# A change to a kernel

A Trainium2 kernel in raw Bass. Each change is traced through the code before it is run; then its result is given, and at the end why.

## The inputs

From the reference program:

~~~python
D_MODEL = 1024
BATCH = 1
SEQ = 512
DEPTH = 2
GRID_W = 64
CTX_LEN = 256
MLA_HEADS = 8
MLA_NOPE = 64
MLA_ROPE = 32
MLA_QK = MLA_NOPE + MLA_ROPE
MLA_V = 64
MLA_Q_RANK = 768
MLA_KV_RANK = 256
MLA_WIDTH = MLA_HEADS * MLA_V
MLA_SCALE = 1.0 / math.sqrt(MLA_QK)
NA_HEADS = 4
NA_HEAD_DIM = 64
NA_WIDTH = NA_HEADS * NA_HEAD_DIM
NA_WIN_R = 8
NA_WIN_C = 16
NA_SCALE = 1.0 / math.sqrt(NA_HEAD_DIM)
POOL_WINDOWS = (2, 4, 8, 16)
POOL_GROUPS = 4
POOL_GROUP_DIM = 64
POOL_WIDTH = POOL_GROUPS * POOL_GROUP_DIM
MIX_WIDTH = MLA_WIDTH + NA_WIDTH + POOL_WIDTH
IN_COLS = MLA_Q_RANK + MLA_KV_RANK + MLA_ROPE + 3 * NA_WIDTH + POOL_WIDTH
D_FF = 2816
N_MOD = 9
ROPE_BASE = 10000.0
Q_BLOCK = 128
EPS = 1e-6
kernel_name = "hybrid_mla_natten_pool_macaron_dit"
_drawn_inputs = setup_inputs
def setup_inputs(seed: int = 0) -> dict:
    key = jax.random.key(seed)
    ks = jax.random.split(key, 24)
    f32 = jnp.float32
    L = DEPTH
    def nrm(k, shape, s):
        return jax.random.normal(k, shape, f32) * s
    return {
        "x": nrm(ks[0], (BATCH, SEQ, D_MODEL), 1.0),
        "c": nrm(ks[1], (BATCH, D_MODEL), 1.0),
        "ctx": nrm(ks[2], (BATCH, CTX_LEN, D_MODEL), 1.0),
        "c_ctx": nrm(ks[3], (D_MODEL,), 1.0),
        "w_mod": nrm(ks[4], (L, D_MODEL, N_MOD * D_MODEL), 0.5 * D_MODEL ** -0.5),
        "b_mod": nrm(ks[5], (L, N_MOD * D_MODEL), 0.02),
        "w_ffn_gate": nrm(ks[6], (L, 2, D_MODEL, D_FF), D_MODEL ** -0.5),
        "w_ffn_up": nrm(ks[7], (L, 2, D_MODEL, D_FF), D_MODEL ** -0.5),
        "w_ffn_down": nrm(ks[8], (L, 2, D_FF, D_MODEL), D_FF ** -0.5),
        "w_in": nrm(ks[9], (L, D_MODEL, IN_COLS), D_MODEL ** -0.5),
        "g_cq": 1.0 + nrm(ks[10], (L, MLA_Q_RANK), 0.05),
        "w_q_up": nrm(ks[11], (L, MLA_Q_RANK, MLA_HEADS * MLA_QK), MLA_Q_RANK ** -0.5),
        "g_ckv": 1.0 + nrm(ks[12], (L, MLA_KV_RANK), 0.05),
        "w_kv_up": nrm(ks[13], (L, MLA_KV_RANK, MLA_HEADS * (MLA_NOPE + MLA_V)), MLA_KV_RANK ** -0.5),
        "g_mla_q": 1.0 + nrm(ks[14], (L, MLA_QK), 0.05),
        "g_mla_k": 1.0 + nrm(ks[15], (L, MLA_QK), 0.05),
        "g_na_q": 1.0 + nrm(ks[16], (L, NA_HEAD_DIM), 0.05),
        "g_na_k": 1.0 + nrm(ks[17], (L, NA_HEAD_DIM), 0.05),
        "na_rpb": nrm(ks[18], (L, NA_HEADS, 2 * NA_WIN_R - 1, 2 * NA_WIN_C - 1), 0.1),
        "w_pool": nrm(ks[19], (L, POOL_GROUPS, POOL_GROUP_DIM, POOL_GROUP_DIM), POOL_GROUP_DIM ** -0.5),
        "pool_scale": 1.0 + nrm(ks[20], (L, POOL_WIDTH), 0.05),
        "w_out": nrm(ks[21], (L, MIX_WIDTH, D_MODEL), MIX_WIDTH ** -0.5),
    }
def setup_inputs(seed=0):
    import zlib
    import numpy as np
    out = dict(_drawn_inputs(seed))
    spreads = {}
    factors = {'ctx': 3.042,
     'g_cq': 8.0,
     'g_ckv': 8.0,
     'g_mla_q': 8.0,
     'g_mla_k': 8.0,
     'g_na_q': 8.0,
     'g_na_k': 8.0,
     'na_rpb': 25.055,
     'pool_scale': 5.949}
    for name, (base, spread) in spreads.items():
        noise = np.random.default_rng([zlib.crc32(name.encode()), seed]).standard_normal(out[name].shape)
        drawn = base * np.exp(spread * noise) if base else spread * noise
        out[name] = __import__('jax').numpy.asarray(drawn.astype(out[name].dtype))
    for name, factor in factors.items():
        out[name] = (out[name] * factor).astype(out[name].dtype)
    return out
~~~

## The kernel

This version passes the check below. Parts that the changes do not touch are left out, as marked.

~~~python
from contextlib import ExitStack
import numpy as np
import concourse.bass as bass
from concourse import mybir
F32 = mybir.dt.float32
F32R = mybir.dt.float32r
ALU = mybir.AluOpType
ACT = mybir.ActivationFunctionType
AX_X = mybir.AxisListType.X
P = 128
D_MODEL = 1024
KD = D_MODEL // P
SEQ, CTX = 512, 256
TOK = SEQ + CTX
PARTS = ((0, SEQ), (SEQ, TOK))
DEPTH = 2
GRID_W = 64
MLA_HEADS, NOPE, ROPE, V_DIM = 8, 64, 32, 64
QK = NOPE + ROPE
Q_RANK, KV_RANK = 768, 256
MLA_SCALE = QK ** -0.5
NA_HEADS, NA_DIM, WIN_R, WIN_C = 4, 64, 8, 16
# ... lines 23 to 34 left out
RPB_R, RPB_C = 2 * WIN_R - 1, 2 * WIN_C - 1
BIAS_SLOTS = RPB_R - 1
STATS = 6
V_BMOD, V_GCQ, V_GCKV, V_PSC, V_GQ, V_GK, V_GNQ, V_GNK, V_C = 0, 72, 78, 80, 82, 83, 84, 85, 86
# ... lines 39 to 59 left out
UNITS = [units_of(l) for l in range(DEPTH)]
# ... lines 61 to 65 left out
PIECES = [("qn", KD, 2560, NA_WIDTH, c * P, P) for c in range(2)] + [("kn", KD, 0, NA_WIDTH, c * P, P) for c in range(2)] + \
# ... lines 67 to 69 left out
T_P = len(MIX_ORDER)
T_WO = T_P + len(PIECES)
PIECE_OF = {"qn": (0, 2, 2560, NA_WIDTH, NA_WIDTH, KD), "kn": (2, 4, 0, NA_WIDTH, NA_WIDTH, KD),
# ... lines 73 to 106 left out
    def half(self, plus=0, times=1):
# ... lines 108 to 134 left out
def program(nc, x, c, ctx_in, c_ctx, w_mod, b_mod, w_gate, w_up, w_down, w_in, g_cq, w_q_up, g_ckv, w_kv_up,
            g_mla_q, g_mla_k, g_na_q, g_na_k, na_rpb, w_pool, pool_scale, w_out,
            k_ident, k_cos, k_sin, k_invcnt, out, na_bias):
    with ExitStack() as ctx:
        def sem(name):
            return ctx.enter_context(nc.semaphore(name))
        base = (nc.sbuf_base + 63) // 64 * 64
        place = {}
        def sb(name, shape, dt, at=None, off=0):
            nonlocal base
            size = int(np.prod(shape[1:])) * 4
            if at is None:
                start, base = base, base + (size + 31) // 32 * 32
            else:
                start = place[at][0] + off
                assert off + size <= place[at][1] + 0, (name, off, size, place[at])
            place[name] = (start, size)
            return nc.alloc_sbuf_tensor_at(name, shape, dt, offset=start)
        xT = sb("xT", [P, KD, TOK], F32)
        sb("wring", [P, 2 * HALF * P + 2 * WREG], F32)
# ... lines 155 to 168 left out
        sb("sarea", [P, 2 * HALF * TOK], F32)
        s_hi = sb("s_hi", [P, HALF, TOK], F32R, "sarea", 0)
        s_lo = sb("s_lo", [P, HALF, TOK], F32R, "sarea", HALF * TOK * 4)
        sb("scratch", [P, 4 * TOK], F32)
# ... lines 173 to 183 left out
        turned = sb("turned", [P, 2, MLA_HEADS // 2 * ROPE], F32, "harea", (KD * TOK + 3 * HALF_Q) * 4)
        k_st = sb("k_st", [P, 3, MLA_HEADS * QK], F32, "wring", hi_at + 2304 * 4)
        RQ, RK = Q_RANK // P, KV_RANK // P
        cq_hi = sb("cq_hi", [P, RQ, TOK], F32R, "sarea", 0)
        cq_lo = sb("cq_lo", [P, RQ, TOK], F32R, "sarea", RQ * TOK * 4)
        ck_at = 2 * RQ * TOK * 4
        ck_hi = sb("ck_hi", [P, RK, TOK], F32R, "sarea", ck_at)
        ck_lo = sb("ck_lo", [P, RK, TOK], F32R, "sarea", ck_at + RK * TOK * 4)
# ... lines 192 to 199 stand in the diff
        wo_first = sb("wo_first", [P, 2, KD * P], F32, "sarea", 8 * TOK * 4)
        pu = sb("pu", [P, POOLW], F32, "sarea", na_at)
        pool_lo = sb("pool_lo", [P, TOK], F32R, "sarea", na_at)
        ps = [sb(f"ps{i}", [P, POOLW], F32, "sarea", na_at + (i + 1) * POOLW * 4) for i in range(2)]
        inv_cnt = sb("inv_cnt", [P, POOLW], F32, "sarea", na_at + 3 * POOLW * 4)
        pool_hi = sb("pool_hi", [P, TOK], F32R, "sarea", na_at + 4 * POOLW * 4)
        pt_hi, pt_lo = (sb(n, [P, TOK // P, 4, P], F32R, "wring", 4 * i * TOK * 4) for i, n in enumerate(("pt_hi", "pt_lo")))
        prob = sb("prob", [P, 3, TOK], F32, "wring", 8 * TOK * 4)
        att_set = [[sb(n, [P, TOK], F32R, at, off * TOK * 4) for n, at, off in places]
                   for places in ((("qs_hi0", "sarea", 8), ("qs_lo0", "sarea", 9), ("ks_hi0", "sarea", 10),
# ... lines 210 to 216 stand in the diff
        nstat = sb("nstat", [P, 2, TOK // P], F32)
        cos_t = sb("cos_t", [P, SEQ // P, ROPE], F32)
        sin_t = sb("sin_t", [P, SEQ // P, ROPE], F32)
        gain_r = sb("gain_r", [P, DEPTH, 2, ROPE], F32)
        turn = sb("turn", [P, 2, 2, SEQ // P, ROPE], F32, "mod_raw", 2 * TOK * 4)
        kr_t = sb("kr_t", [P, TOK // P, ROPE], F32, "mod_acc", 0)
        kr_n = sb("kr_n", [P, TOK // P, ROPE], F32, "mod_acc", TOK // P * ROPE * 4)
        kr_tmp = sb("kr_tmp", [P, SEQ // P, ROPE], F32, "mod_acc", 2 * (TOK // P) * ROPE * 4)
        u_stat = sb("u_stat", [P, 2, 4, MLA_HEADS], F32)
        c_stat = sb("c_stat", [P, 7, 8], F32)
        stat = sb("stat", [P, STATS, 3], F32)
        ident = sb("ident", [P, P], F32)
# ... lines 229 to 238 left out
        pair = [ctx.enter_context(nc.psum_tensor(f"pair{i}", [P, 1024], F32)) for i in range(2)]
        pmid = ctx.enter_context(nc.psum_tensor("pmid", [P, 1024], F32))
        psum2 = ctx.enter_context(nc.psum_tensor("psum2", [P, 1024], F32))
        mod_row_ps = [x[0:2, a:a + MOD_GROUP * P] for x in (pmid, psum2) for a in (0, 512)]
        x_loaded, const_loaded = sem("x_loaded"), sem("const_loaded")
# ... lines 244 to 250 left out
        mod_loaded, mod_step, mod_summed, mod_pair_read = (
            sem(f"mod_{k}") for k in ("loaded", "step", "summed", "pair_read"))
        mod_first_loaded = [sem(f"mod_first_loaded{i}") for i in range(START_MOD // MOD_GROUP)]
        mod_done, mod_row_act, mod_row_dve = sem("mod_done"), sem("mod_row_act"), sem("mod_row_dve")
        mod_turned, mod_started = sem("mod_turned"), sem("mod_started")
        mv_ready = sem("mv_ready")
        gate_ready = sem("gate_ready")
        n_sq, n_acc, n_sum, n_std, n_rstd = (sem(f"n_{k}") for k in ("sq", "acc", "sum", "std", "rstd"))
        n_bc, n_t, n_hi, n_lo = (sem(f"n_{k}") for k in ("bc", "t", "hi", "lo"))
        s_hi_done = sem("s_hi_done")
        bias_neg, bias_filled, bias_stored = sem("bias_neg"), sem("bias_filled"), sem("bias_stored")
        table_loaded, turn_ready = sem("table_loaded"), sem("turn_ready")
        inv_loaded = sem("inv_loaded")
        pads_set, pool_step, pool_hi_done, pool_lo_done = (
            sem(n) for n in ("pads_set", "pool_step", "pool_hi_done", "pool_lo_done"))
        c_sq, c_added, c_hi, c_sum, c_read, c_root = (sem(f"c_{k}") for k in ("sq", "added", "hi", "sum", "read", "root"))
        u_sq, u_sum, u_std, u_rec, u_t = (sem(f"u_{k}") for k in ("sq", "sum", "std", "rec", "t"))
        k_summed, k_refined = sem("k_summed"), sem("k_refined")
        kr_out, kr_sq, kr_sum, kr_turn = (sem(f"kr_{k}") for k in ("out", "sq", "sum", "turn"))
        q_part, q_turned, k_staged = sem("q_part"), sem("q_turned"), sem("k_staged")
# ... lines 271 to 278 stand in the diff
        s_lo_done = sem("s_lo_done")
        out_staged, out_stored = sem("out_staged"), [sem("out_stored0"), sem("out_stored1")]
        def load(eng, t, src, dst):
            if not (t.stride == 0 and t.const < 2):
                eng.wait_ge(w_lo_done, t.n(-1))
            eng.dma_start(dst, src).then_inc(w_loaded[t.odd], 16)
        def split_hi(eng, t, w, done, raw=w_raw):
# ... lines 286 to 290 left out
            eng.activation(w_hi[:, t.odd, 0:w], raw[:, t.odd, 0:w], ACT.Copy).then_inc(w_hi_done, 1)
        def split_lo(eng, t, w, raw=w_raw):
# ... lines 293 to 295 left out
            eng.tensor_tensor(w_lo[:, t.odd, 0:w], raw[:, t.odd, 0:w], w_hi[:, t.odd, 0:w].bitcast(F32),
                              ALU.subtract).then_inc(w_lo_done, 1)
# ... lines 298 to 301 left out
        def products(eng, outs, chunks, rhs, cols, before_chunk=None):
# ... lines 303 to 306 left out
            for k in range(chunks):
                if before_chunk:
                    before_chunk(k)
                first, end = k == 0, k == chunks - 1
# ... lines 311 to 321 left out
        def wtile(t, per=P):
# ... lines 323 to 357 left out
        def norm_std(eng, q):
# ... lines 359 to 363 left out
            eng.activation(nstat[:, 0, 0:m], n["psum"][:, 0:m], ACT.Sqrt, bias=eps[:, 0:1],
                           scale=1.0 / (n["chunks"] * P)).then_inc(n_std, 1)
# ... lines 366 to 429 left out
        for l in range(DEPTH):
            for b in range(3):
# ... lines 432 to 434 left out
                add_norm(chunks=KD, w=w, src=lambda k, w=w: x_chunk(k, w), psum=psum2, mods=mv_count,
                         scale=lambda k, p: mv[:, 0, k, p:p + 1], shift=lambda k, p: mv[:, 1, k, p:p + 1],
# ... lines 437 to 673 left out
        def mo(l, kind, c=0):
# ... lines 675 to 714 left out
        def unit_product(eng, l, u):
            kind, g, t = UNITS[l][u]
            o = uo(l, u)
            _, p_end, off, pitch, n, chunks = PIECE_OF[unit_key(UNITS[l][u])]
# ... lines 719 to 721 left out
            for k in range(chunks):
                ah, al = hi[:, k, t * P:(t + 1) * P], lo[:, k, t * P:(t + 1) * P]
                for c in range(0, n, 512):
                    m = min(512, n - c)
                    at, dst = off + k * pitch + c, pair[o.odd][:, c:c + m]
# ... lines 727 to 800 left out
        def y_cols(l):
            return q_cols(l)
        def mix_tile_load(eng, l, n):
            t = Nth(0, 1, MIX_T0[l] + n)
            if n >= T_P:
                kind, chunks, _, _, c0, m = PIECES[n - T_P]
# ... lines 807 to 831 left out
        def wo_load(eng, l, t, raw=w_raw):
# ... lines 833 to 835 left out
        def mix_sp(eng, l):
# ... lines 837 to 844 left out
            nb = att_chunks(l)
            eng.wait_ge(ev_act, EV_ACT[l + 1])
            eng.wait_ge(ev_dve, EV_DVE[l + 1])
            eng.wait_ge(bias_stored, 16 * bias_dmas)
# ... lines 849 to 860 stand in the diff
        def piece_views(l, p):
            _, chunks, off, pitch, c0, m = PIECES[p]
            t = Nth(0, 1, MIX_T0[l] + T_P + p)
            hi, lo = (x[:, off:off + chunks * pitch].rearrange("p (k m) -> p k m", k=chunks)[:, :, c0:c0 + m]
                      for x in (reg_hi, reg_lo))
            return t, w_raw[:, t.odd, 0:chunks * m].rearrange("p (k m) -> p k m", k=chunks), hi, lo
        def piece_hi(eng, l, p):
            t, raw, hi, _ = piece_views(l, p)
# ... lines 869 to 872 left out
            eng.activation(hi, raw, ACT.Copy).then_inc(w_hi_done, 1)
        def piece_lo(eng, l, p):
            t, raw, hi, lo = piece_views(l, p)
            eng.wait_ge(w_hi_done, t.n(1))
            eng.tensor_tensor(lo, raw, hi.bitcast(F32), ALU.subtract).then_inc(w_lo_done, 1)
# ... lines 878 to 886 left out
        def unit_heads(kind, o):
            if kind == "kv":
                return pair[o.odd][:, :].rearrange("p (h d) -> p h d", d=NOPE + V_DIM)[:, :, 0:NOPE]
            d = QK if kind == "q" else NA_DIM
# ... lines 891 to 898 stand in the diff
            t0 = MIX_T0[l]
            x_norm_act(eng, X_NORM[l, 1])
            for n, (kind, c) in enumerate(MIX_ORDER):
                t, outs = Nth(0, 1, t0 + n), mix_outs(l, n)
                if MIX_ORDER[n + 1:] and MIX_ORDER[n + 1][0] == "wpool":
                    eng.wait_ge(pool_step, pool_steps(l, MIX_ORDER[n + 1][1] + 1))
                    for a, b, at in pool_parts(l):
                        eng.activation(pool_hi[:, a:b], ps[0][:, at:at + b - a], ACT.Copy)\
                           .then_inc(pool_hi_done, 2 // len(pool_parts(l)))
                if kind in ("cq", "ckv"):
                    o = outs[0]
                    i, added, w, acc_x, hi, _, gain = latent(l, kind, c)
                    eng.wait_ge(acc_done, o.n(1))
                    if c == 0:
                        eng.activation(acc_x[:, 0:w], pair[o.odd][:, 0:w], ACT.Square).then_inc(c_sq, 1)
                    else:
                        if added >= 2:
                            eng.wait_ge(c_added, added - 1)
                        eng.activation(sq[:, added % 2, 0:w], pair[o.odd][:, 0:w], ACT.Square).then_inc(c_sq, 1)
# ... lines 918 to 924 left out
            for s in range(len(units) + 2):
                if s < len(units):
                    (kind, g, t), o, nu = units[s], uo(l, s), NORMED[l][s]
                    eng.wait_ge(acc_done, o.n(1))
                    if kind == "vn":
                        eng.activation(kr_t[:, t, :], pair[o.odd][:, NA_WIDTH:VN_PITCH], ACT.Copy).then_inc(kr_out, 1)
# ... lines 931 to 933 left out
                    else:
                        if s == 0:
                            eng.wait_ge(c_added, 6 * (l + 1))
                        if nu >= 2:
                            eng.wait_ge(u_sum, nu - 1)
# ... lines 939 to 945 stand in the diff
                    dst, gain = (q_f, V_GQ) if kind == "q" else (k_f, V_GK)
                    for b in range(TURNS[kind]):
                        h = 4 * (g + b)
                        eng.wait_ge(u_t, TURN_AT[l][s - 2] + b + 1)
                        eng.activation(dst[0:QK, h:h + 4, t * P:(t + 1) * P],
                                       turn_bank(l, s - 2, b)[0:QK, :].rearrange("p (h t) -> p h t", h=4), ACT.Copy,
                                       scale=vecs[0:QK, l, gain:gain + 1]).then_inc(ev_act, 1)
                if s < len(units) and units[s][0] != "vn":
# ... lines 954 to 958 left out
                    bias = eps[:, 0:1]
                    if kind == "q":
                        eng.wait_ge(c_read, C_READS * l + 1)
                        bias = c_stat[:, 0, t:t + 1]
                    elif kind == "kv":
                        bias = 0.0
                    eng.activation(u_stat[:, nu % 2, 1, 0:heads], u_stat[:, nu % 2, 0, 0:heads], ACT.Sqrt, bias=bias,
                                   scale=1.0 / (NA_DIM if kind in ("qn", "kn") else QK)).then_inc(u_std, 1)
                if s == 2:
                    eng.wait_ge(c_read, C_READS * l + 2)
                    eng.activation(c_stat[:, 2, 0:6], c_stat[:, 1, 0:6], ACT.Sqrt).then_inc(c_root, 1)
# ... lines 970 to 973 left out
                if s < len(units) and units[s] == ("kv", 0, 3):
                    eng.wait_ge(ev_act, EV_ACT[l + 1] - 2 * (TOK // P))
                    attention_split_hi(eng, l, 0, slice(0, 1))
            eng.wait_ge(ev_act, EV_ACT[l + 1])
            attention_split_hi(eng, l, 0, slice(1, 2))
# ... lines 979 to 985 stand in the diff
            for a, b in ((0, 3), (3, 4)):
                for i in steps(eng, a, b):
# ... lines 988 to 996 left out
        def mix_dve(eng, l):
# ... lines 998 to 1043 left out
            for s in range(len(units) + 2):
# ... lines 1045 to 1059 left out
                if s >= 2 and units[s - 2][0] in ("qn", "kn"):
                    kind_e, _, t_e = units[s - 2]
                    at, gain = (0, V_GNQ) if kind_e == "qn" else (2, V_GNK)
# ... lines 1063 to 1080 left out
                if s < len(units) and kind != "vn":
# ... lines 1082 to 1086 left out
                    if kind == "kv":
                        done = 3 * (TOK // P * l + t)
                        tmp = u_stat[:, nu % 2, 3, :]
                        eng.scalar_tensor_tensor(tmp, rec, -0.5 / QK, rec, ALU.mult, ALU.mult).then_inc(k_refined, 1)
                        eng.wait_ge(k_refined, done + 1)
                        eng.tensor_tensor(tmp, tmp, u_stat[:, nu % 2, 0, :], ALU.mult).then_inc(k_refined, 1)
                        eng.wait_ge(k_refined, done + 2)
                        eng.scalar_tensor_tensor(rec, tmp, 1.5, rec, ALU.add, ALU.mult).then_inc(k_refined, 1)
# ... lines 1095 to 1098 left out
                    if kind in ("qn", "kn"):
                        eng.tensor_tensor(na_st[:, i % 3, :].rearrange("p (h d) -> p h d", d=NA_DIM), unit_heads(kind, o),
                                          spread(NA_DIM), ALU.mult).then_inc(acc_free[o.odd], 1)
                    elif kind == "q":
                        eng.tensor_tensor(q_st[:, i % 3, :].rearrange("p (h d) -> p h d", d=QK), unit_heads(kind, o),
                                          spread(QK), ALU.mult).then_inc(acc_free[o.odd], 1)
                    else:
                        st = k_st[:, t % 3, :].rearrange("p (h d) -> p h d", d=QK)
                        eng.tensor_tensor(st[:, :, 0:NOPE], unit_heads(kind, o), spread(NOPE), ALU.mult).then_inc(k_staged, 1)
                        eng.wait_ge(kr_turn, l + 1)
# ... lines 1109 to 1116 stand in the diff
            attention_dve(eng, l)
            w, cols = y_cols(l)[-1][1], y_cols(l)
            split_lo(eng, Nth(0, 1, t0 + T_WO), KD * P, wo_first)
            eng.wait_ge(y_hi_done, KD * (l + 1))
            eng.tensor_tensor(h_lo[:, 5, 0:w], y_src(5, w), h_hi[:, 5, 0:w].bitcast(F32), ALU.subtract)\
# ... lines 1122 to 1138 left out
        PARTS_TURNED = [0, 5 + 3 * 2 * (SEQ // P)]
# ... lines 1140 to 1156 left out
        def turn_keys(eng, l):
            n, part = SEQ // P, PARTS_TURNED[l]
# ... lines 1159 to 1171 left out
        def turn_queries(eng, l):
            heads, part, first = MLA_HEADS // 2, PARTS_TURNED[l] + 5, first_unit(l, "q")
            for u, (kind, g, t) in enumerate(UNITS[l]):
# ... lines 1175 to 1188 left out
                table = turn[:, 0, 1, t, :].rearrange("p (a h d) -> p a h d", a=2, h=2)
# ... lines 1190 to 1195 left out
        def mix_pool(eng, l):
            done = pool_steps(l, 0)
            for c in range(2):
                first = mo(l, "pool", 0).const if c == 0 else mo(l, "y", 1).const + 1
# ... lines 1200 to 1230 left out
        def att_chunks(l):
            return 12 if l < DEPTH - 1 else 8
        ATT_C0 = [0, 6 * 12]
        ATT_SPLITS = 21
        def chunk_info(l, c):
            pair_n, c = divmod(c, att_chunks(l))
            per = att_chunks(l) // 2
            j, q0 = c // per, (c % per) * P
            kind, i = ("mla", pair_n) if pair_n < 4 else ("na", pair_n - 4)
            return kind, i, j, q0, (PARTS if q0 < SEQ else PARTS[1:])
        def n_chunks(l):
            return 6 * att_chunks(l)
        def att_group(l, c):
            kind, i, j, q0, _ = chunk_info(l, c)
            return (2 * i + j, q0 == 0) if kind == "mla" else (MLA_HEADS + i, q0 == 0 and j == 0)
        def group_first(l, g):
            per = att_chunks(l) // 2
            return g * per if g < MLA_HEADS else (MLA_HEADS + 2 * (g - MLA_HEADS)) * per
        GROUPS = MLA_HEADS + 2
        def splits(g, w=TOK):
            qh, ql, kh, kl = att_set[g % 2]
            if g < MLA_HEADS:
                return 2 * g, [(q_f[0:QK, g, 0:w], qh[0:QK, 0:w], ql[0:QK, 0:w]), (k_f[0:QK, g, :], kh[0:QK, :], kl[0:QK, :])]
            i = g - MLA_HEADS
            out = [(na_f[:, i, 0:w], qh[:, 0:w], ql[:, 0:w]), (na_f[:, i + 2, :], kh[:, :], kl[:, :])]
# ... lines 1256 to 1276 stand in the diff
            w = y_cols(l)[-1][1]
            eng.activation(h_hi[:, k, 0:w], y_src(k, w), ACT.Copy).then_inc(y_hi_done, 1)
        def wait_if(eng, semaphore, value):
            if value > 0:
                eng.wait_ge(semaphore, value)
        def attention_pe(eng, l):
            c0, n = ATT_C0[l], n_chunks(l)
# ... lines 1284 to 1289 stand in the diff
                    g, new = att_group(l, s)
                    qh, ql, kh, kl = att_set[g % 2]
                    rows = slice(0, QK) if kind == "mla" else slice(j * NA_DIM, (j + 1) * NA_DIM)
# ... lines 1293 to 1317 stand in the diff
                    kind, i, j, q0, keys = chunk_info(l, 2 * b)
# ... lines 1319 to 1338 stand in the diff
            for src, hi, lo in splits(g, q_width(l))[1][which]:
                eng.activation(hi, src, ACT.Copy).then_inc(a_hi, 1)
        def attention_act(eng, l):
            c0, n = ATT_C0[l], n_chunks(l)
            eng.wait_ge(ev_dve, EV_DVE[l + 1])
            def split(g):
                attention_split_hi(eng, l, g)
# ... lines 1346 to 1378 stand in the diff
                        eng.wait_ge(a_s, c0 + s)
                        split(g + 1)
        def attention_pool(eng, l):
            n, w = n_chunks(l), y_cols(l)[-1][1]
            def split(g):
                first, operands = splits(g, w)
                for m, (src, hi, lo) in enumerate(operands):
                    if g == 0 and m == 1:
                        continue
                    eng.wait_ge(a_hi, ATT_SPLITS * l + first + m + 1)
                    eng.tensor_tensor(lo, src, hi.bitcast(F32), ALU.subtract).then_inc(a_lo, 1)
            split(0)
            for s in range(n):
# ... lines 1392 to 1394 left out
                for k in y_split_at(l, s):
                    eng.wait_ge(y_hi_done, KD * l + Y_ORDER.index(k) + 1)
                    eng.tensor_tensor(h_lo[:, k, 0:w], y_src(k, w), h_hi[:, k, 0:w].bitcast(F32), ALU.subtract)\
                       .then_inc(y_lo_done, 1)
        def attention_dve(eng, l):
            c0, n = ATT_C0[l], n_chunks(l)
            src, hi, lo = splits(0)[1][1]
# ... lines 1402 to 1444 stand in the diff
        bias_dmas = 2 * (DEPTH * NA_HEADS + WIN_C - 1)
        o_final = O_END
        block = ctx.enter_context(nc.Block())
        def first_mod_load(eng, n):
            cols = slice(n * MOD_GROUP * P, (n + 1) * MOD_GROUP * P)
# ... lines 1450 to 1452 left out
        def _(sp):
            sp.dma_start(ident[:, :], k_ident).then_inc(const_loaded, 16)
# ... lines 1455 to 1493 left out
        def _(pool):
# ... lines 1495 to 1506 left out
            table = na_rpb.rearrange("l h r c -> (l h) r c")
            heads = DEPTH * NA_HEADS
            for par in range(2):
                slots = slice(1 - par, 1 - par + BIAS_SLOTS)
                for lh in steps(pool, 0, heads):
                    first, n = WIN_C // 2, GRID_W - WIN_C + 1
                    at = windows[par, lh, first, 0, 0]
                    dst = bass.AP(at.tensor, at.offset, [[BIAS_SLOTS * GRID_W + 1, n], [GRID_W, BIAS_SLOTS], [1, WIN_C]])
# ... lines 1515 to 1526 left out
        def _(pe):
# ... lines 1528 to 1553 left out
            for tc in range(SEQ // P):
# ... lines 1555 to 1559 left out
                for k in range(KD):
                    last = pe.transpose(pair[o % 2][:, k * P:(k + 1) * P], xT[:, k, tc * P:(tc + 1) * P],
                                        ident[:, :])
                last.then_inc(acc_done, 1)
        @block.scalar
# ... lines 1565 to 1570 stand in the diff
            act.wait_ge(const_set, 2)
            for o in range(DEPTH, N_START):
                act.wait_ge(acc_free[o % 2], o // 2 + 1)
            for k in range(KD):
                norm_square(act, X_NORM[0, 0], Nth(k, 0, k))
            for n in MOD_ORDER[1::2]:
                mod_row_wait(act, n)
                act.activation(mod_rows[0:2, n, :], mod_row_ps[n], ACT.Copy).then_inc(mod_row_act, 1)
# ... lines 1579 to 1590 left out
        def _(dve):
# ... lines 1592 to 1638 left out
def constants():
    ident = np.eye(P, dtype=np.float32)
# ... lines 1641 to 1671 left out
~~~

## The check

Each version is built for the chip and then run in the instruction-level simulator with its race detector on. The run must end, and the outputs must be finite and agree with the reference within bounds. A version can fail by a data race, a semaphore race, a deadlock, NaN or inf, wrong values, a read of memory that it has not written, or a refusal by the build. The simulator fills memory that was never written with NaN and refuses most reads of bytes that still belong to an earlier tile.

## Change 1, to the kernel above

~~~diff
--- before.py
+++ after.py
@@ -192,8 +192,7 @@
         na_at = ck_at + 2 * RK * TOK * 4
         na_f = sb("na_f", [P, 4, TOK], F32, "sarea", na_at)
         vn_f = sb("vn_f", [P, TOK // P, NA_WIDTH], F32, "sarea", na_at + 4 * TOK * 4)
-        v_hi = sb("v_hi", [P, TOK // P, MLA_HEADS * V_DIM], F32R, "sarea", 0)
-        v_lo = sb("v_lo", [P, TOK // P, MLA_HEADS * V_DIM], F32R, "sarea", 4 * TOK * 4)
+        v_both = sb("v_both", [P, TOK // P, MLA_HEADS, 2 * V_DIM], F32R, "sarea", 0)
         y_f = sb("y_f", [P, 6, TOK], F32, "harea", KD * TOK * 4)
         vn_hi = sb("vn_hi", [P, TOK // P, NA_WIDTH], F32R, "sarea", 14 * TOK * 4)
         vn_lo = sb("vn_lo", [P, TOK // P, NA_WIDTH], F32R, "sarea", na_at + 4 * TOK * 4)
@@ -210,7 +209,11 @@
                                    ("ks_lo0", "sarea", 11)),
                                   (("qs_hi1", "sarea", 12), ("qs_lo1", "sarea", 13), ("ks_hi1", "wring", 11),
                                    ("ks_lo1", "wring", 12)))]
+        ident_r = sb("ident_r", [P, P], F32R)
         na_tt = sb("na_tt", [P, 2, BIAS_SLOTS * GRID_W], F32, "scratch", 0)
+        na_lo = sb("na_lo", [P, 2, BIAS_SLOTS * GRID_W], F32R, "scratch", 0)
+        na_hi = sb("na_hi", [P, 2, BIAS_SLOTS * GRID_W], F32R, "wring", 13 * TOK * 4)
+        inv_sum = sb("inv_sum", [P, TOK], F32, "scratch", 3 * TOK * 4)
         mod_raw = sb("mod_raw", [P, KD, 2 * P], F32)
         mod_acc = sb("mod_acc", [P, 2, 2 * P], F32)
         yp_f = sb("yp_f", [P, 2, TOK], F32, "mod_raw", 0)
@@ -271,8 +274,10 @@
         ev_dve, ev_act = sem("ev_dve"), sem("ev_act")
         w_loaded_pool = sem("w_loaded_pool")
         a_hi, a_lo, v_hi_done = sem("a_hi"), sem("a_lo"), sem("v_hi_done")
-        a_s, a_max, a_exp, a_rsum, a_copied, a_t, a_pth, a_ptl, a_pv, a_out, a_bias = (
-            sem(f"a_{k}") for k in ("s", "max", "exp", "rsum", "copied", "t", "pth", "ptl", "pv", "out", "bias"))
+        a_s, a_max, a_exp, a_rsum, a_copied, a_t, a_pth, a_ptl, a_pv, a_out = (
+            sem(f"a_{k}") for k in ("s", "max", "exp", "rsum", "copied", "t", "pth", "ptl", "pv", "out"))
+        a_inv, a_scaled = sem("a_inv"), sem("a_scaled")
+        bias_hi_done, bias_lo_done, ident_ready = sem("bias_hi_done"), sem("bias_lo_done"), sem("ident_ready")
         a_latent_t, a_latent_hi, a_latent_lo = (sem(f"a_latent_{k}") for k in ("t", "hi", "lo"))
         tt_loaded = [sem("tt_loaded0"), sem("tt_loaded1")]
         y_hi_done, y_lo_done, y_last_done = sem("y_hi_done"), sem("y_lo_done"), sem("y_last_done")
@@ -849,12 +854,12 @@
             for i in range(2):
                 for j in range(2):
                     if i:
-                        eng.wait_ge(a_max, ATT_C0[l] + 4 * nb + (nb // 2) * (j + 1))
+                        eng.wait_ge(a_s, ATT_C0[l] + 4 * nb + (nb // 2) * j + SEQ // P)
                     eng.dma_start(na_tt[:, j, :], na_bias[l, 2 * i + j]).then_inc(tt_loaded[j], 16)
             eng.wait_ge(a_s, ATT_C0[l] + group_first(l, MLA_HEADS + 1))
             for j in range(2):
                 wo_load(eng, l, Nth(j, 1, MIX_T0[l] + T_WO), wo_first)
-            eng.wait_ge(a_out, (ATT_C0[l] + 6 * nb) // 2)
+            eng.wait_ge(a_scaled, 6 * (l + 1))
             for i in steps(eng, 1, KD // 2):
                 for j in range(2):
                     wo_load(eng, l, Nth(i, 2, MIX_T0[l] + T_WO + j))
@@ -891,8 +896,8 @@
             return pair[o.odd][:, 0:4 * d].rearrange("p (h d) -> p h d", d=d)
         def unit_values(o):
             return pair[o.odd][:, :].rearrange("p (h d) -> p h d", d=NOPE + V_DIM)[:, :, NOPE:]
-        def token_values(v, t):
-            return v[:, t, :].rearrange("p (h d) -> p h d", d=V_DIM)
+        def token_values(half, t):
+            return v_both[:, t, :, half * V_DIM:(half + 1) * V_DIM]
         def pool_parts(l):
             return ((0, SEQ, 2 * PAD + CTX), (SEQ, TOK, PAD))[:len(q_cols(l))]
         def mix_act(eng, l):
@@ -939,7 +944,7 @@
                         eng.activation(unit_squares(kind, nu), unit_heads(kind, o), ACT.Square).then_inc(u_sq, 1)
                     if kind == "kv":
                         eng.wait_ge(c_read, C_READS * l + 3)
-                        eng.activation(token_values(v_hi, t), unit_values(o), ACT.Copy, scale=c_stat[:, 3, t:t + 1])\
+                        eng.activation(token_values(0, t), unit_values(o), ACT.Copy, scale=c_stat[:, 3, t:t + 1])\
                            .then_inc(v_hi_done, 1)
                 if s >= 2 and units[s - 2][0] in ("q", "kv"):
                     kind, g, t = units[s - 2]
@@ -979,7 +984,7 @@
             attention_act(eng, l)
             w = y_cols(l)[-1][1]
             split_hi(eng, Nth(0, 1, t0 + T_WO), KD * P, None, wo_first)
-            eng.wait_ge(a_out, y_done(l, 5))
+            eng.wait_ge(a_scaled, y_done(l, 5))
             y_hi(eng, l, 5)
             split_hi(eng, Nth(0, 1, t0 + T_WO + 1), KD * P, None, wo_first)
             eng.preload_act_table_set("sqrt_and_others")
@@ -1109,8 +1114,8 @@
                         eng.tensor_tensor(st[:, :, NOPE:], kr_n[:, t, :].unsqueeze(1).broadcast_to([P, heads, ROPE]),
                                           spread(ROPE), ALU.mult).then_inc(k_staged, 1)
                         eng.wait_ge(v_hi_done, TOK // P * l + t + 1)
-                        eng.scalar_tensor_tensor(token_values(v_lo, t), unit_values(o), c_stat[:, 3, t:t + 1],
-                                                 token_values(v_hi, t).bitcast(F32), ALU.mult, ALU.subtract)\
+                        eng.scalar_tensor_tensor(token_values(1, t), unit_values(o), c_stat[:, 3, t:t + 1],
+                                                 token_values(0, t).bitcast(F32), ALU.mult, ALU.subtract)\
                            .then_inc(acc_free[o.odd], 1)
                 if s < len(units) and units[s] in SPLIT_AT:
                     piece_lo(eng, l, SPLIT_AT[units[s]])
@@ -1256,21 +1261,32 @@
             if i == 0:
                 out.append((vn_f[:, :, :], vn_hi[:, :, :], vn_lo[:, :, :]))
             return 2 * MLA_HEADS + 3 * i, out
-        def own_scores(l, c):
+        def biased(l, c):
             kind, _, _, q0, _ = chunk_info(l, c)
-            return kind == "mla" or q0 >= SEQ
+            return kind == "na" and q0 < SEQ
+        def bias_tables(l, c):
+            kind, i, j, _, _ = chunk_info(l, c)
+            return 4 * l + 2 * i + j + 1
+        def bias_at(l, s):
+            nb = att_chunks(l)
+            per = nb // 2
+            return {2: (0, 0), 4: (0, 1), 4 * nb + per + 2: (1, 0), 5 * nb + 2: (1, 1)}.get(s)
+        PROBS = [(pmid[:, 0:SEQ], pmid[:, SEQ:TOK]), (psum2[:, 0:SEQ], pmid[:, TOK:TOK + CTX])]
+        def probs_at(c, part):
+            return PROBS[c % 2][part]
+        weighted, inverse = psum2[:, 512:512 + 2 * P], psum2[:, 512 + 2 * P:1024]
+        def pair_ends(l, s):
+            nb = att_chunks(l)
+            return (s - 6) // nb if s >= 6 and (s - 6) % nb == nb - 2 else None
         def latent_parts(l, c):
             return sum(1 for layer in range(l + 1) for x in range(c if layer == l else n_chunks(layer))
                        if chunk_info(layer, x)[3] < SEQ)
-        def bias_steps(l, c):
-            return sum(2 for layer in range(l + 1) for x in range(c if layer == l else n_chunks(layer))
-                       if not own_scores(layer, x))
         Y_ORDER = [0, 1, 2, 3, 6, 7, 4, 5]
         def y_split_at(l, s):
             pair_n, at = divmod(s, att_chunks(l))
             return {1: [0], 2: [1], 3: [2], 4: [3, 6, 7], 5: [4]}.get(pair_n, []) if at == 7 else []
         def y_done(l, k):
-            return (ATT_C0[l] + (k + 1) * att_chunks(l)) // 2
+            return 6 * l + k + 1
         def y_src(k, w):
             return y_f[:, k, 0:w] if k < 6 else yp_f[:, k - 6, 0:w]
         def y_hi(eng, l, k):
@@ -1284,6 +1300,7 @@
             for u in (len(UNITS[l]) - 2, len(UNITS[l]) - 1):
                 eng.wait_ge(acc_free[uo(l, u).odd], read_out(uo(l, u)))
             eng.wait_ge(ev_act, EV_ACT[l + 1])
+            eng.wait_ge(ident_ready, 1)
             for s in range(n + 4):
                 if s < n:
                     kind, i, j, q0, keys = chunk_info(l, s)
@@ -1293,25 +1310,31 @@
                     if new:
                         eng.wait_ge(a_lo, ATT_SPLITS * l + splits(g)[0] + len(splits(g)[1]))
                     wait_if(eng, a_exp, c0 + s - 1)
+                    if biased(l, s):
+                        eng.wait_ge(bias_lo_done, bias_tables(l, s))
                     for a, b in keys:
                         dst, q = pair[s % 2][:, a:b], slice(q0, q0 + P)
                         eng.matmul(dst, qh[rows, q], kh[rows, a:b], start=True, stop=False)
                         eng.matmul(dst, qh[rows, q], kl[rows, a:b], start=False, stop=False)
+                        if biased(l, s) and a == 0:
+                            first = (BIAS_SLOTS // 2 - 1 - 2 * (q0 // P)) * GRID_W
+                            for table in (na_hi, na_lo):
+                                eng.matmul(dst, ident_r[:, :], table[:, j, first:first + SEQ], start=False, stop=False)
                         last = eng.matmul(dst, ql[rows, q], kh[rows, a:b], start=False, stop=True)
                     last.then_inc(a_s, 1)
                 if 2 <= s < n + 2:
                     c = s - 2
                     keys = chunk_info(l, c)[4]
                     eng.wait_ge(a_exp, c0 + c + 1)
-                    for part, (a, b) in enumerate(PARTS):
+                    for part, (a, b) in reversed(list(enumerate(PARTS))):
                         if a < keys[0][0]:
                             continue
                         if part == 0:
-                            wait_if(eng, a_latent_lo, latent_parts(l, c))
+                            wait_if(eng, a_latent_lo, latent_parts(l, c - 1))
                         else:
                             wait_if(eng, a_ptl, c0 + c)
                         for k in range(a // P, b // P):
-                            last = eng.transpose(pmid[:, k * P:(k + 1) * P], prob[:, c % 3, k * P:(k + 1) * P], ident[:, :])
+                            last = eng.transpose(probs_at(c, part)[:, k * P - a:(k + 1) * P - a], prob[:, c % 3, k * P:(k + 1) * P], ident[:, :])
                         last.then_inc((a_latent_t, a_t)[part], 1)
                 if s >= 4:
                     b, part = (s - 4) // 2, s % 2
@@ -1319,20 +1342,28 @@
                     kc = [k for k in range(TOK // P) if k * P >= keys[0][0]]
                     if part == 0:
                         eng.wait_ge(a_ptl, c0 + 2 * b + 2)
-                        wait_if(eng, a_out, c0 // 2 + b - 1)
+                        wait_if(eng, a_latent_lo, latent_parts(l, 2 * b + 2))
+                        wait_if(eng, a_out, c0 // 2 + b)
+                        wait_if(eng, a_inv, c0 // 2 + b)
                         eng.wait_ge(a_rsum, c0 + 2 * b + 2)
                         for h in range(2):
-                            at = (b % 2) * 512 + (2 + h) * P
-                            eng.matmul(psum2[:, at:at + P], stat[:, (2 * b + h) % STATS, 2:3].broadcast_to([P, P]),
+                            eng.matmul(inverse[:, h * P:(h + 1) * P], stat[:, (2 * b + h) % STATS, 2:3].broadcast_to([P, P]),
                                        ident[:, :], start=True, stop=True)
-                    vh, vl = (v_hi, v_lo) if kind == "mla" else (vn_hi, vn_lo)
-                    dst = psum2[:, (b % 2) * 512:(b % 2) * 512 + 2 * P].rearrange("p (c q) -> p c q", c=2)
+                    dst = weighted.rearrange("p (c q) -> p c q", c=2)
                     slots = slice(2 * (b % 2), 2 * (b % 2) + 2)
                     for k in kc[:len(kc) // 2] if part == 0 else kc[len(kc) // 2:]:
                         ph, pl = pt_hi[:, k, slots, :], pt_lo[:, k, slots, :]
-                        eng.matmul(dst, vh[:, k, i * P:(i + 1) * P], ph, start=k == kc[0], stop=False)
-                        eng.matmul(dst, vh[:, k, i * P:(i + 1) * P], pl, start=False, stop=False)
-                        last = eng.matmul(dst, vl[:, k, i * P:(i + 1) * P], ph, start=False, stop=k == kc[-1])
+                        first, end = k == kc[0], k == kc[-1]
+                        if kind == "mla":
+                            if first:
+                                eng.matmul(dst, v_both[:, k, 2 * i + j, :], ph, start=True, stop=False)
+                            last = eng.matmul(dst[0:V_DIM], v_both[:, k, 2 * i + j, 0:V_DIM], pl, start=False, stop=False)
+                            if not first:
+                                last = eng.matmul(dst, v_both[:, k, 2 * i + j, :], ph, start=False, stop=end)
+                        else:
+                            eng.matmul(dst, vn_hi[:, k, i * P:(i + 1) * P], ph, start=first, stop=False)
+                            eng.matmul(dst, vn_hi[:, k, i * P:(i + 1) * P], pl, start=False, stop=False)
+                            last = eng.matmul(dst, vn_lo[:, k, i * P:(i + 1) * P], ph, start=False, stop=end)
                     if part:
                         last.then_inc(a_pv, 1)
         def attention_split_hi(eng, l, g, which=slice(None)):
@@ -1346,33 +1377,41 @@
             for s in range(n + 5):
                 for k in y_split_at(l, s):
                     if k < 6:
-                        eng.wait_ge(a_out, y_done(l, k))
+                        eng.wait_ge(a_scaled, y_done(l, k))
                     y_hi(eng, l, k)
+                if s >= 6 and s % 2 == 0:
+                    b = (s - 6) // 2
+                    kind, i, j, q0, _ = chunk_info(l, 2 * b)
+                    r = slice(j * 64, j * 64 + 64)
+                    other = r if kind == "na" else slice(64 - j * 64, 128 - j * 64)
+                    eng.wait_ge(a_pv, c0 // 2 + b + 1)
+                    wait_if(eng, a_scaled, 6 * l + (2 * b) // att_chunks(l))
+                    eng.activation(inv_sum[r, q0:q0 + 2 * P], inverse[r, :], ACT.Copy).then_inc(a_inv, 1)
+                    eng.activation(y_f[r, i if kind == "mla" else 4 + i, q0:q0 + 2 * P], weighted[other, :], ACT.Copy)\
+                       .then_inc(a_copied, 1)
                 if 2 <= s < n + 2:
                     c = s - 2
                     if c >= 4:
                         eng.wait_ge(a_pv, c0 // 2 + (c - 4) // 2 + 1)
-                    for a, b in chunk_info(l, c)[4]:
+                    for a, b in reversed(chunk_info(l, c)[4]):
                         if a == 0:
                             eng.wait_ge(a_latent_t, latent_parts(l, c) + 1)
                         else:
                             eng.wait_ge(a_t, c0 + c + 1)
-                        eng.activation(pt_hi[:, a // P:b // P, c % 4, :], pmid[:, a:b].rearrange("p (k q) -> p k q", q=P),
+                        eng.activation(pt_hi[:, a // P:b // P, c % 4, :],
+                                       probs_at(c, int(a > 0)).rearrange("p (k q) -> p k q", q=P),
                                        ACT.Copy).then_inc(a_latent_hi if a == 0 else a_pth, 1)
-                if s >= 6 and s % 2 == 0:
-                    b = (s - 6) // 2
-                    kind, i, j, q0, _ = chunk_info(l, 2 * b)
-                    r, bank = slice(j * 64, j * 64 + 64), (b % 2) * 512
-                    eng.wait_ge(a_pv, c0 // 2 + b + 1)
-                    eng.activation(y_f[r, i if kind == "mla" else 4 + i, q0:q0 + 2 * P], psum2[r, bank:bank + 2 * P],
-                                   ACT.Copy).then_inc(a_copied, 1)
                 if s < n:
                     kind, i, j, q0, keys = chunk_info(l, s)
                     a, b = keys[0][0], TOK
                     eng.wait_ge(a_max, c0 + s + 1)
                     wait_if(eng, a_t, c0 + s - 2)
-                    eng.activation(prob[:, s % 3, a:b], pair[s % 2][:, a:b] if own_scores(l, s) else prob[:, s % 3, a:b],
-                                   ACT.Exp, bias=stat[:, s % STATS, 0:1], accum_out=stat[:, s % STATS, 1:2]).then_inc(a_exp, 1)
+                    wait_if(eng, a_latent_t, latent_parts(l, s - 2))
+                    eng.activation(prob[:, s % 3, a:b], pair[s % 2][:, a:b], ACT.Exp, bias=stat[:, s % STATS, 0:1], accum_out=stat[:, s % STATS, 1:2]).then_inc(a_exp, 1)
+                if bias_at(l, s):
+                    i, j = bias_at(l, s)
+                    eng.wait_ge(tt_loaded[j], 16 * (2 * l + i + 1))
+                    eng.activation(na_hi[:, j, :], na_tt[:, j, :], ACT.Copy).then_inc(bias_hi_done, 1)
                 if s < n:
                     g, new = att_group(l, s)
                     if new and g + 1 < GROUPS:
@@ -1402,43 +1441,46 @@
             eng.wait_ge(a_hi, ATT_SPLITS * l + 2)
             eng.tensor_tensor(lo, src, hi.bitcast(F32), ALU.subtract).then_inc(a_lo, 1)
             for s in range(n + 5):
+                if s >= 6 and s % 2 == 0:
+                    b = (s - 6) // 2
+                    kind, i, j, q0, _ = chunk_info(l, 2 * b)
+                    r = slice(j * 64, j * 64 + 64)
+                    y = y_f[r, i if kind == "mla" else 4 + i, q0:q0 + 2 * P]
+                    eng.wait_ge(a_copied, c0 // 2 + b + 1)
+                    if kind == "mla":
+                        eng.tensor_tensor(y, y, weighted[r, :], ALU.add).then_inc(a_out, 1)
+                    else:
+                        eng.sem_inc(a_out, 1)
+                k = pair_ends(l, s)
+                if k is not None:
+                    eng.wait_ge(a_out, (c0 + (k + 1) * att_chunks(l)) // 2)
+                    eng.wait_ge(a_inv, (c0 + (k + 1) * att_chunks(l)) // 2)
+                    w = y_cols(l)[-1][1]
+                    eng.tensor_tensor(y_f[:, k, 0:w], y_f[:, k, 0:w], inv_sum[:, 0:w], ALU.mult).then_inc(a_scaled, 1)
                 if s < n:
-                    kind, i, j, q0, keys = chunk_info(l, s)
-                    a, b = keys[0][0], TOK
-                    scores = pair[s % 2][:, a:b]
+                    a, b = chunk_info(l, s)[4][0][0], TOK
                     eng.wait_ge(a_s, c0 + s + 1)
-                    if not own_scores(l, s):
-                        first = (BIAS_SLOTS // 2 - 1 - 2 * (q0 // P)) * GRID_W
-                        if q0 == 0:
-                            eng.wait_ge(tt_loaded[j], 16 * (2 * l + i + 1))
-                        eng.wait_ge(a_t, c0 + s - 2)
-                        eng.tensor_tensor(prob[:, s % 3, 0:SEQ], pair[s % 2][:, 0:SEQ], na_tt[:, j, first:first + SEQ],
-                                          ALU.add).then_inc(a_bias, 1)
-                        eng.tensor_copy(prob[:, s % 3, SEQ:TOK], pair[s % 2][:, SEQ:TOK]).then_inc(a_bias, 1)
-                        eng.wait_ge(a_bias, bias_steps(l, s) + 2)
-                        scores = prob[:, s % 3, :]
-                    eng.tensor_reduce(stat[:, s % STATS, 0:1], scores, AX_X, ALU.max, negate=True).then_inc(a_max, 1)
+                    eng.tensor_reduce(stat[:, s % STATS, 0:1], pair[s % 2][:, a:b], AX_X, ALU.max, negate=True).then_inc(a_max, 1)
+                if bias_at(l, s):
+                    i, j = bias_at(l, s)
+                    eng.wait_ge(bias_hi_done, 4 * l + 2 * i + j + 1)
+                    eng.tensor_tensor(na_lo[:, j, :], na_tt[:, j, :], na_hi[:, j, :].bitcast(F32), ALU.subtract)\
+                       .then_inc(bias_lo_done, 1)
                 if 1 <= s <= n:
                     c = s - 1
                     eng.wait_ge(a_exp, c0 + c + 1)
                     if c >= STATS:
                         eng.wait_ge(a_pv, c0 // 2 + (c - STATS) // 2 + 1)
                     eng.reciprocal(stat[:, c % STATS, 2:3], stat[:, c % STATS, 1:2]).then_inc(a_rsum, 1)
-                if s >= 6 and s % 2 == 0:
-                    b = (s - 6) // 2
-                    kind, i, j, q0, _ = chunk_info(l, 2 * b)
-                    r, bank = slice(j * 64, j * 64 + 64), (b % 2) * 512
-                    y = y_f[r, i if kind == "mla" else 4 + i, q0:q0 + 2 * P]
-                    eng.wait_ge(a_copied, c0 // 2 + b + 1)
-                    eng.tensor_tensor(y, y, psum2[r, bank + 2 * P:bank + 4 * P], ALU.mult).then_inc(a_out, 1)
                 if 2 <= s < n + 2:
                     c = s - 2
-                    for a, b in chunk_info(l, c)[4]:
+                    for a, b in reversed(chunk_info(l, c)[4]):
                         if a == 0:
                             eng.wait_ge(a_latent_hi, latent_parts(l, c) + 1)
                         else:
                             eng.wait_ge(a_pth, c0 + c + 1)
-                        eng.tensor_tensor(pt_lo[:, a // P:b // P, c % 4, :], pmid[:, a:b].rearrange("p (k q) -> p k q", q=P),
+                        eng.tensor_tensor(pt_lo[:, a // P:b // P, c % 4, :],
+                                          probs_at(c, int(a > 0)).rearrange("p (k q) -> p k q", q=P),
                                           pt_hi[:, a // P:b // P, c % 4, :].bitcast(F32), ALU.subtract)\
                            .then_inc(a_latent_lo if a == 0 else a_ptl, 1)
         blocks = ["ff0", "mix0", "ff1", "ff2", "mix1", "ff3"]
@@ -1565,6 +1607,8 @@
         def _(act):
             for n in range(1, START_MOD // MOD_GROUP, 2):
                 first_mod_load(act, n)
+            act.wait_ge(const_loaded, 16)
+            act.activation(ident_r[:, :], ident[:, :], ACT.Copy).then_inc(ident_ready, 1)
             act.wait_ge(acc_free[0], 1)
             for j in range(2):
                 act.activation(cs[:, :, j], vecs[:, 0, V_C + j * KD:V_C + (j + 1) * KD], ACT.Silu).then_inc(cs_ready, 1)
~~~

### Trace

1. Hunks in order.
 - `v_both` [P,6,8,128] at sarea 0 replaces `v_hi`/`v_lo`.
 - New `ident_r`; `na_lo` over `na_tt`; `na_hi` at wring 13·TOK; `inv_sum` at scratch 3·TOK.
 - Semaphores: `a_bias` goes; `a_inv`, `a_scaled`, `bias_hi_done`, `bias_lo_done` and `ident_ready` come.
 - SP: reload of `na_tt` waits on `a_s`; later `wo_load`s wait on `a_scaled`.
 - `token_values` takes a half; ACT and DVE value writes follow; `y_hi` waits on `a_scaled`.
 - Helpers: `biased`, `bias_at`, `PROBS`, `weighted`, `inverse`, `pair_ends`, `y_done`.
 - PE: bias by matmul, two transpose banks, one PV bank, joint hi/lo values.
 - ACT and DVE: copies moved earlier, bias split added, normalisation once per pair.
 - Start: ACT makes `ident_r`.

2. Space. `v_both` is 6·8·128 = 6144 floats = 8·TOK, the old pair's span. `na_hi` takes floats 9984 to 11776 of wring. The "qn" piece needs 2560+8·256 = 4608 in the region, so wring has at least 2816+9216 = 12032 if HALF is 11, as 22 tiles of D_FF suggest; `ks_lo1` ends at 9984. `inv_sum` starts at float 2304, `na_tt` ends at 1792. `ident_r` adds 512 bytes; the total cannot be formed.

3. Does the interleaved `v_both` overwrite `cq_hi` too early? Token 0 now writes floats 0..1023. All q products must be over. ACT at unit ("kv",0,3) waits for `EV_ACT[l + 1] - 2 * (TOK // P)`, all evictions but the twelve of kv. ACT's value write also follows `acc_done` of its own kv product, and TensorE completes matmuls in program order. The `UNITS` list is left out, but this wait fits q first, which is likely the order.

4. Score bias. For q0 = 0, `first` = 6·64 = 384, ending at 896 = 14·64; for q0 = 384 it is 0. Identity times table gives table[q,k]. It lands in `pair[..][:, 0:512]`, one bank, between the start and stop matmuls. `ident_r`, `na_hi` and `na_lo` are F32R written by compute engines as F32R.

5. Are the tables ready? Layer 0, nb = 12: `bias_at` fires at s = 2, 4, 56, 62, counts 1 to 4; use starts at chunks 48, 54, 60, 66. Layer 1, nb = 8: s = 2, 4, 38, 42, use at 32, 36, 40, 44. Tuple (0,0) is truthy. The reload for (1,0) in layer 1 waits for `a_s` = c0+36, (1,1) for c0+40: the four biased chunks of the old head are finished, so PE is done with both tables. ACT overwrites `na_hi` only after `tt_loaded`. DVE writes `na_lo` in place over `na_tt` after `bias_hi_done`, same address element by element. Chunk 40 needs the s = 38 split, which needs a_s of 36: no cycle.

6. The removed DVE block held `eng.wait_ge(a_t, c0 + s - 2)` protecting `prob`. Only exp writes `prob` now, and it waits for both `a_t` and `a_latent_t` up to chunk s-3. As the transposes now end with the latent part, the second wait covers it, and it is there.

7. Transpose banks. Even latent: pmid bank 0; odd latent: psum2 bank 0; both contexts: pmid bank 1. Context of c waits `a_ptl` ≥ c0+c, so every earlier context read is over, shared bank included. Latent of c waits `latent_parts(l, c - 1)`, covering c-2, the same bank's last user. For c = 0 the range is empty and earlier layers count. The norm and turn users of these banks end before `ev_act`/`ev_dve`; PE's first transpose follows an exp that ACT issues after waiting on both.

8. PV bank, psum2 512..1023. Part 0 waits `a_out` and `a_inv` at c0//2+b, so block b-1 has been read out. `inverse` start=True clears bits, not data, as the Trainium skill says for PSUM; the second start leaves the first half intact, and the `weighted` start spoils nothing because `inverse` no longer accumulates. MLA, k first: 128 columns hi|lo times ph start all rows, then rows 0..63 add hi·pl; later k add onto set bits. Part 1 ends with the `stop=end` ph product. Context blocks have kc = [4,5], one per part.

9. Rows. j = 0: r = 0..63 holds hi, `other` = 64..127 holds lo. j = 1: r holds lo, `other` = 0..63 holds hi. Copy plus add gives the sum in either case. For NA `other` is r, and only the copy counts.

10. Can `eng.sem_inc(a_out, 1)` overtake an earlier DVE add? A sequencer update does not wait for engine completion. Before it, DVE waits `a_copied` for b; ACT waited `a_pv` for b; PE waited `a_out` for b-1. Every earlier increment has landed. The reader it releases is ACT's copy, awaited directly.

11. Scaling. `pair_ends`: layer 0, s = 16 gives k = 0, last s = 76 = n+4 gives k = 5. Layer 1: 12 and 52 = n+4. DVE waits `a_out` and `a_inv` before reading y and `inv_sum`, covering its own add. ACT may overwrite `inv_sum` for pair k after `a_scaled` ≥ 6l+k. `y_done` = 6l+k+1 matches. `y_hi` for k = 0 at s = 19 or 15 follows scaling at 16 or 12; k = 3 in layer 1 at 39 follows 36.

12. Is there a cycle? ACT at s waits a_pv of (s-6)/2, issued by PE at s-1. That needs exp s-3, DVE lo s-4 and, at PE s-2, `a_out` from DVE's start of s-2, which needs ACT's start of s-2. Each edge goes to an earlier trip or to an earlier point of one. First trip s = 6: PV 0 at PE 4 and 5 needs lo 0 and 1 from DVE 3, reciprocal 1 from DVE 2. It runs.

13. `stat` and `pt`: slot reuse at c-6 and c-4 stays behind `a_pv`; `pt_lo` is transitively behind ACT's wait through `a_pth`.

14. Startup. `act.wait_ge(const_loaded, 16)` against the SP load of `ident`. If further DMAs add to `const_loaded`, 16 could be met by a mixture, since increments of two DMAs can fill one count. The remaining SP lines are left out; the printed one is the only increment seen. PE gets `ident_ready` before attention.

15. Weighing. No printed line leads to a failure. The riskiest new access is the single PV bank shared by `weighted` and `inverse`; it is closed by `wait_if(eng, a_out, c0 // 2 + b)` with `wait_if(eng, a_inv, c0 // 2 + b)`. The unseen increments of `const_loaded` and the unseen space total remain as doubt. The forecast is a pass.

Verdict before the run: it passes the check (chance of passing: 77 in 100).

### Result

The version passed the check. It also gave the right result on a Trainium2 chip.

## Why change 1 passed

A near version failed with a data race:

~~~text
PsumBankConflict: PSUM bank conflict (core 0): DVE READ(psum2) and the earlier Activation READ(psum2) both use PSUM bank 7, partitions 0-31, and nothing orders them: the earlier instruction is Activation instruction #326 and engine DVE is only synchronized with Activation instructions through #325.
Prior Instruction I-13238 : ACT Activation out=[dt.float32@inv_sum_112_set:[[768, 64], [1, 256]]] in=[dt.float32@psum2_set+768:[[1024, 64], [1, 256]], 0, 1, 0] func=ActivationFunctionType.Copy  update:S[a_inv]++1
[cut]
~~~

From that version to this one:

~~~diff
--- before.py
+++ after.py
@@ -1386,8 +1386,8 @@
                     other = r if kind == "na" else slice(64 - j * 64, 128 - j * 64)
                     eng.wait_ge(a_pv, c0 // 2 + b + 1)
+                    wait_if(eng, a_scaled, 6 * l + (2 * b) // att_chunks(l))
+                    eng.activation(inv_sum[r, q0:q0 + 2 * P], inverse[r, :], ACT.Copy).then_inc(a_inv, 1)
                     eng.activation(y_f[r, i if kind == "mla" else 4 + i, q0:q0 + 2 * P], weighted[other, :], ACT.Copy)\
                        .then_inc(a_copied, 1)
-                    wait_if(eng, a_scaled, 6 * l + (2 * b) // att_chunks(l))
-                    eng.activation(inv_sum[r, q0:q0 + 2 * P], inverse[r, :], ACT.Copy).then_inc(a_inv, 1)
                 if 2 <= s < n + 2:
                     c = s - 2
~~~

The fragile place is the second bank of `psum2`, where this change puts both `weighted` and `inverse`. ACT reads it twice per block, into `inv_sum` and into `y_f`, and for an MLA block DVE then reads `weighted[r, :]` in `eng.tensor_tensor(y, y, weighted[r, :], ALU.add)`. DVE's gate is `eng.wait_ge(a_copied, c0 // 2 + b + 1)`. Here `a_copied` rises on the second ACT read. ScalarE's queue is strict FIFO, so the gate covers both.

The near version put the `y_f` copy first. Its message names the pair: DVE's read of `psum2`, and Activation #326, the copy from `psum2_set+768` to `inv_sum` that increments `a_inv`. DVE was ordered only through #325, and nothing made it wait on `a_inv` before the add. `wait_if(eng, a_inv, c0 // 2 + b)` on PE guards the next write, and the `a_inv` wait in `pair_ends` guards the scaling; neither separates these two reads.

The deciding rule is in the Trainium skill's PSUM page and in the message: two engines may not use one bank and quadrant at once, reads against reads included, so disjoint columns do not help. The skill reports the same pairing as a hardware error on trn2; no chip run of the near version is shown. In the kernel before the change, ACT made one read there and `a_copied` followed it.

The trace in hindsight. The forecast was right, but the trace never tested the pair that decides the case, ACT's `inverse` read against DVE's add in one bank. On who may touch the bank when, step 8 checked only PE's next write, step 9 only the rows, and step 15 closed the shared bank with the `a_out` and `a_inv` waits on PE, which do not order those two reads. Steps 10 and 11 used `a_copied` and `a_inv` without asking which ACT read each covers. Step 15's claim that those waits close the bank is therefore false: the near version has both of them and raced. Step 1's "two transpose banks" fits only the latent part; with the contexts there are three, as step 7 lists. Step 2 rested on a guessed HALF and on left-out pieces, step 3 on the left-out `UNITS`, step 14 on left-out SP lines. The pass settles the space total and the `const_loaded` doubt for this version.

To carry over. When a change packs two results into one PSUM bank, list every engine's reads of that bank and check that the semaphore releasing the second engine covers the first engine's last access there, since reads at disjoint columns still collide.
